# A change to a kernel

A Trainium2 kernel in raw Bass. Each change is traced through the code before it is run; then its result is given, and at the end why.

## The inputs

From the reference program:

~~~python
D_MODEL = 1024
BATCH = 1
SEQ = 512
DEPTH = 1
CHUNK = 64
N_MEM = 256
EPS = 1e-6
A_HEADS = 16
A_KV_HEADS = 2
A_HEAD_DIM = 64
A_GROUP = A_HEADS // A_KV_HEADS
WINDOW = 128
WIN_CHUNKS = WINDOW // CHUNK
KEY_SPAN = WIN_CHUNKS * CHUNK
REL_BUCKETS = 32
REL_MAX_DIST = WINDOW
X_HEADS = 4
X_HEAD_DIM = 128
POOL_WINDOWS = (2, 4, 8, 16)
POOL_GROUPS = len(POOL_WINDOWS)
POOL_GROUP_DIM = 128
POOL_WIDTH = POOL_GROUPS * POOL_GROUP_DIM
N_BRANCH = 3
D_FF = -(-8 * D_MODEL // 768) * 256
A_Q = A_HEADS * A_HEAD_DIM
A_KV = A_KV_HEADS * A_HEAD_DIM
X_Q = X_HEADS * X_HEAD_DIM
IN_COLS = A_Q + 2 * A_KV + X_Q + POOL_WIDTH + N_BRANCH * D_MODEL
kernel_name = "hybrid_swa_sink_pool_memxattn_block"
_drawn_inputs = setup_inputs
def setup_inputs(seed: int = 0) -> dict:
    key = jax.random.key(seed)
    ks = jax.random.split(key, 24)
    f32 = jnp.float32
    def nrm(k, shape, fan_in):
        return jax.random.normal(k, shape, f32) * (fan_in ** -0.5)
    def gain(k, shape):
        return jnp.ones(shape, f32) + 0.02 * jax.random.normal(k, shape, f32)
    L = DEPTH
    return {
        "x": jax.random.normal(ks[0], (BATCH, SEQ, D_MODEL), f32),
        "mem": jax.random.normal(ks[1], (BATCH, N_MEM, D_MODEL), f32),
        "norm_mix_pre": gain(ks[2], (L, D_MODEL)),
        "norm_mix_post": gain(ks[3], (L, D_MODEL)),
        "norm_mem": gain(ks[4], (L, D_MODEL)),
        "w_in": nrm(ks[5], (L, D_MODEL, IN_COLS), D_MODEL),
        "rel_bias": 0.1 * jax.random.normal(ks[6], (REL_BUCKETS, A_HEADS), f32),
        "attn_sinks": 0.5 * jax.random.normal(ks[7], (L, A_HEADS), f32),
        "w_mem_kv": nrm(ks[8], (L, D_MODEL, 2 * X_Q), D_MODEL),
        "w_pool_map": nrm(ks[9], (L, POOL_GROUPS, POOL_GROUP_DIM, POOL_GROUP_DIM), POOL_GROUP_DIM),
        "pool_scale": gain(ks[10], (L, POOL_WIDTH)),
        "w_branch_a": nrm(ks[11], (L, A_Q, D_MODEL), A_Q),
        "w_branch_x": nrm(ks[12], (L, X_Q, D_MODEL), X_Q),
        "w_branch_p": nrm(ks[13], (L, POOL_WIDTH, D_MODEL), POOL_WIDTH),
        "w_out": nrm(ks[14], (L, D_MODEL, D_MODEL), D_MODEL),
        "norm_ffn_pre": gain(ks[15], (L, D_MODEL)),
        "norm_ffn_post": gain(ks[16], (L, D_MODEL)),
        "w_ffn_gate": nrm(ks[17], (L, D_MODEL, D_FF), D_MODEL),
        "w_ffn_up": nrm(ks[18], (L, D_MODEL, D_FF), D_MODEL),
        "w_ffn_down": nrm(ks[19], (L, D_FF, D_MODEL), D_FF),
    }
def setup_inputs(seed=0):
    import zlib
    import numpy as np
    out = dict(_drawn_inputs(seed))
    spreads = {}
    factors = {'norm_mix_pre': 3.073,
     'norm_mix_post': 3.653,
     'norm_mem': 8.0,
     'rel_bias': 14.997,
     'attn_sinks': 64.0,
     'pool_scale': 9.841,
     'norm_ffn_pre': 3.447,
     'norm_ffn_post': 51.976}
    for name, (base, spread) in spreads.items():
        noise = np.random.default_rng([zlib.crc32(name.encode()), seed]).standard_normal(out[name].shape)
        drawn = base * np.exp(spread * noise) if base else spread * noise
        out[name] = __import__('jax').numpy.asarray(drawn.astype(out[name].dtype))
    for name, factor in factors.items():
        out[name] = (out[name] * factor).astype(out[name].dtype)
    return out
~~~

## The kernel

This version passes the check below. Parts that the changes do not touch are left out, as marked.

~~~python
import math
from contextlib import ExitStack
import numpy as np
import concourse.bass as bass
from concourse import mybir
F32 = mybir.dt.float32
F32R = mybir.dt.float32r
BF16 = mybir.dt.bfloat16
ALU = mybir.AluOpType
ACT = mybir.ActivationFunctionType
AX_X = mybir.AxisListType.X
P = 128
SEQ, D, N_MEM = 512, 1024, 256
TT, MT, KT = SEQ // P, N_MEM // P, D // P
CHUNK = 64
NC_ = SEQ // CHUNK
A_HEADS, HD, GROUPS = 16, 64, 2
KEYS = 2 * CHUNK
X_HEADS = 4
POOL_WINDOWS = (2, 4, 8, 16)
PAD = 16
# ... lines 22 to 30 left out
PIN_COL = QX_COL + X_HEADS * P
GATE_COL = PIN_COL + 4 * P
A_UNITS = GROUPS * NC_ // 2
X_UNITS = X_HEADS
# ... lines 35 to 52 left out
    large = exact + (np.log(np.maximum(n, 1) / exact) / np.log(KEYS / exact) * (nb - exact)).astype(np.int32)
    ids = (rel > 0) * nb + np.where(n < exact, n, np.minimum(large, nb - 1))
    cuts = [0] + [i for i in range(1, len(ids)) if ids[i] != ids[i - 1]] + [len(ids)]
    return [(a, b, int(ids[a])) for a, b in zip(cuts, cuts[1:])]
def products():
# ... lines 58 to 64 stand in the diff
    steps += [[("pin", g)] for g in range(4)]
    def gates(jp):
        return [[("gate", 6 * jp + 2 * b + i)] for b in range(3) for i in range(2)]
    def merge(jp):
        a = [[("a", 2 * jp)], [("a", 2 * jp + 1)]]
        return a + [[("p", j), ("x", j)] for j in (2 * jp, 2 * jp + 1)]
    steps += gates(0) + gates(1)
    steps += merge(0) + gates(2) + merge(1) + gates(3) + merge(2) + merge(3)
    steps[MEM_SUM].append(("mem_sum", 0))
    steps[MEM_SUM + 2].append(("mem_scale", 0))
    first = steps.index([("pin", 0)])
    for g in range(4):
        steps[first + 3 + 2 * g].append(("map", g))
    n = len(steps)
    stream = [("step", s) for s in range(n)]
    for c, at in ((1, n - 2), (0, n - 6)):
        stream[at:at] = [("out", 2 * c), ("out", 2 * c + 1)]
    stream += [("out", k) for k in range(4, KT)]
    stream += [("ffn", e) for e in range(4)]
    stream += [("down", k) for k in range(FT)]
    return steps, stream
def encoder_block(nc, x, x_t, mem_t, g_mix_pre, g_mix_post, g_mem, w_in, rel_bias, sinks, w_mem_kv, w_pool_map,
                  pool_scale, w_branch_a, w_branch_x, w_branch_p, w_out, g_ffn_pre, g_ffn_post,
                  w_gate, w_up, w_down, out):
    steps, stream = plan()
    NS = len(steps)
    tiles = [t for s in steps for t in s]
    tile_no = {t: n for n, t in enumerate(tiles)}
    step_end = np.cumsum([len(s) for s in steps]).tolist()
    at_stream = {g: n for n, g in enumerate(stream)}
    UNIT0 = steps.index([("q", 5)])
    copied_kinds = ("mem", "k", "v", "q", "qx", "pin", "gate")
    copied_no, merged_no = {}, {}
    for t in tiles:
        d = copied_no if t[0] in copied_kinds else merged_no
# ... lines 100 to 102 left out
    def row_bcast(v, n=D):
        return ap(v, 0, [[0, P], [1, n]])
    BASE = 16512
    def sb(name, kb, shape, dt=F32):
# ... lines 107 to 114 stand in the diff
    k_dup = sb("k_dup", 96, [P, GROUPS, CHUNK + SEQ])
    v_c = sb("v_c", 100.5, [P, NC_, P])
    raw_early = sb("raw_early", 104.5, [P, 2, 1024])
    bias = sb("bias", 104.5, [P, GROUPS, 4, KEYS])
    mv = sb("mv", 108.5, [P, MT, X_HEADS, P])
# ... lines 120 to 122 left out
    mrg_hi, mrg_lo = sb("mrg_hi", 96, [P, KT, SEQ], F32R), sb("mrg_lo", 112, [P, KT, SEQ], F32R)
    oa_hi, oa_lo = sb("oa_hi", 128, [P, 8, SEQ], F32R), sb("oa_lo", 144, [P, 8, SEQ], F32R)
    xT_in = sb("xT_in", 128, [P, KT, SEQ])
    x_in = sb("x_in", 128, [P, TT, D])
    memT_in = sb("memT_in", 144, [P, KT, N_MEM])
    square0 = sb("square0", 152, [P, D])
    mem_sq = sb("mem_sq", 160, [P, KT, N_MEM])
    diag = sb("diag", 168, [P, MT, P])
    x_diag = sb("x_diag", 170, [P, TT, P])
    x_rows = [sb("x_row", 116.5, [P, SEQ]), sb("x_row_late", 202, [P, SEQ])]
# ... lines 133 to 139 stand in the diff
    qx = sb("qx", 192, [P, X_HEADS, SEQ])
    mk = sb("mk", 200, [P, X_HEADS, N_MEM])
    mixed = [sb(f"mixed{i}", 192 + 2 * i, [P, SEQ]) for i in range(2)]
    part = sb("part", 200, [P, SEQ])
    out_at = [40, 48, 56, 64, 72, 80, 88, 196]
    wo_hi = [sb(f"wo_hi{k}", a, [P, D], F32R) for k, a in enumerate(out_at)]
    wo_lo = [sb(f"wo_lo{k}", a + 4, [P, D], F32R) for k, a in enumerate(out_at)]
    x1 = sb("x1", 128, [P, TT, D])
    g_post_b = sb("g_post_b", 144, [P, D])
    h2 = {}
    for i, b in enumerate(("B11", "B21", "B12", "B22")):
        h2[b] = [sb(f"{b}_{part}", 148 + 8 * i + 4 * m, [P, 4, 2 * P], F32R) for m, part in enumerate(("hi", "lo"))]
    for i, b in enumerate(("T1", "T2", "T3", "T4")):
        h2[b] = [sb(f"{b}_{part}", 40 + 8 * i + 4 * m, [P, 4, 2 * P], F32R) for m, part in enumerate(("hi", "lo"))]
    y = [sb(f"y{i}", 180 + 4 * i, [P, D]) for i in range(2)]
    g_ffn_pre_b = sb("g_ffn_pre_b", 188, [P, D])
    f = sb("f", 84, [P, FT, SEQ])
    plain = {b: sb(f"{b}_f32", 112 + 4 * i, [P, 4, 2 * P]) for i, b in enumerate(("B11", "B21", "B12", "B22"))}
    plain |= {b: sb(f"{b}_f32", 96 + 4 * i, [P, 4, 2 * P]) for i, b in enumerate(("T1", "T2", "T3", "T4"))}
    sums = [sb("sum_odd", 180, [P, 4, 2 * P]), sb("sum_even", 184, [P, 4, 2 * P])]
    op_at = [72, 76, 80, 16, 20, 24, 28]
    op_slot = [[sb(f"op{i}_{part}", a, [P, 4, 2 * P], F32R) for a, part in zip(at, ("hi", "lo"))]
               for i, at in enumerate(((72, 76), (80, 192), (16, 20), (24, 28)))]
    up_out, gate_out = sb("up_out", 32, [P, 2, SEQ]), sb("gate_out", 36, [P, 2, SEQ])
    kept = {u: sb(u, 196 + 2 * n, [P, 2, 2 * P]) for n, u in enumerate(("U1", "U2", "U3"))}
    y_post = [sb(f"y_post{i}", 32 + 4 * i, [P, D]) for i in range(2)]
    down_at = [180, 188, 148, 156, 48, 40, 56, 64, 172]
    ND = len(down_at)
    wd_hi = [sb(f"wd_hi{k}", a, [P, D], F32R) for k, a in enumerate(down_at)]
# ... lines 169 to 175 left out
    ident = sb("ident", 206, [P, P])
# ... lines 177 to 190 left out
    rstd = small("rstd", [P, 20])
# ... lines 192 to 199 left out
    NORM_X, NORM_MIX, NORM_POST, NORM_MEM = 0, TT, 3 * TT, 4 * TT
    norm_parts = [1] * NORM_MIX + [2, 1] * TT + [2] * TT
    norm_part = [sum(norm_parts[:n]) for n in range(len(norm_parts))]
    with ExitStack() as ctx:
        pair = [ctx.enter_context(nc.psum_tensor(f"pair{i}", [P, 2, SEQ], F32)) for i in range(4)]
        def bk(i):
            return pair[i // 2][:, i % 2, :]
        def row_bank(t, h):
            return bk(2 * PAIR_OF[t] + h)
# ... lines 209 to 211 left out
        for n, t in enumerate(tiles):
            step = next(i for i, end in enumerate(step_end) if n < end)
            free = 3 if UNIT0 - 2 <= step <= UNIT0 + 2 * UNITS + 1 else 4
            last = {b: m for m, b in enumerate(bank_of)}
            b = min(range(free), key=lambda i: last.get(i, -1))
            bank_of.append(b)
            bank_before[n] = last.get(b)
        last_in_o_bank = max(n for n, b in enumerate(bank_of) if b == O_BANK and n < step_end[UNIT0])
        first_in_o_bank = min(n for n, b in enumerate(bank_of) if b == O_BANK and n >= step_end[UNIT0])
# ... lines 221 to 227 stand in the diff
        x_diag_ready, x_scaled, x_row_ready = (sem(n) for n in ("x_diag_ready", "x_scaled", "x_row_ready"))
        x_again = [sem(f"x_again{i}") for i in range(TT)]
        gain_loaded = {n: sem(f"gain_{n}") for n in ("mem", "pre", "post", "ffn_pre", "ffn_post")}
        rel_loaded, rel_built, rel_saved, bias_loaded = (sem(n) for n in ("rel_loaded", "rel_built", "rel_saved", "bias_loaded"))
        smalls_loaded = sem("smalls_loaded")
        consts_ready, pads_ready, warmed = sem("consts_ready"), sem("pads_ready"), sem("warmed")
        ones_ready = sem("ones_ready")
        pool_chain, vec_chain = sem("pool_chain"), sem("vec_chain")
        weights_hi, weights_split = sem("weights_hi"), sem("weights_split")
        half_in, half_hi, half_split = sem("half_in"), sem("half_hi"), sem("half_split")
        mem_hi_done, mem_split = sem("mem_hi_done"), sem("mem_split")
        mem_squared, mem_summed, mem_rstd_ready, diag_ready = (sem(n) for n in ("mem_squared", "mem_summed", "mem_rstd_ready", "diag_ready"))
        squares_summed, rstd_ready = sem("squares_summed"), sem("rstd_ready")
        rows_normed, rows_turned, turned_hi, turned_split = (sem(n) for n in ("rows_normed", "rows_turned", "turned_hi", "turned_split"))
# ... lines 242 to 247 stand in the diff
        out_full, rows_gained, x1_ready = sem("out_full"), sem("rows_gained"), sem("x1_ready")
        ffn_full, silu_ready, f_ready, f_hi_done, f_split = (sem(n) for n in ("ffn_full", "silu_ready", "f_ready", "f_hi_done", "f_split"))
        plain_ready, t_hi_done, t_split = sem("plain_ready"), sem("t_hi_done"), sem("t_split")
        block_in = {b: sem(f"{b}_in") for b in ("A11", "A12", "A21", "A22")}
        sums_ready = sem("sums_ready")
        ops_hi, ops_split, product_done = sem("ops_hi"), sem("ops_split"), sem("product_done")
        kept_ready, blocks_out, silu_done = sem("kept_ready"), sem("blocks_out"), sem("silu_done")
        down_used, down_full, result_ready, stored = (sem(n) for n in ("down_used", "down_full", "result_ready", "stored"))
# ... lines 256 to 260 left out
        def chunk_halves(first):
# ... lines 262 to 267 left out
            else:
                t, i = steps[n][0]
                if t == "p":
                    return [v[:, :, P * i:P * i + 2 * P] for v in (wp_v, wx_v)]
                if t == "mem":
# ... lines 273 to 275 left out
                elif t == "gate":
                    v, col = w_in_v, GATE_COL + D * (i % 6 // 2) + 2 * P * (i // 6)
# ... lines 278 to 282 left out
        def raw_view(s):
            r = raw_of(s // 2)
            if stream[s][0] in ("out", "down"):
                return r[:, s % 2, :]
            return r[:, :, :].rearrange("p a (k c) -> p (a k) c", c=2 * P)[:, :, P * (s % 2):P * (s % 2) + P]
        def split_at(s):
            kind, n = stream[s]
            if kind == "step":
                return w_hi[n % 3][:, :, :], w_lo[n % 3][:, :, :]
            if kind == "ffn":
                return w_hi[n % 4][:, :, :], w_lo[n % 4][:, :, :]
            if kind == "out":
                return wo_hi[n][:, :], wo_lo[n][:, :]
            return wd_hi[n % ND][:, :], wd_lo[n % ND][:, :]
# ... lines 297 to 303 stand in the diff
                eng.wait_ge(tile_full, len(tiles))
                eng.wait_ge(mrg_split, KT)
            elif kind == "ffn" and n < 3:
                eng.wait_ge(tile_full, len(tiles))
            elif kind == "ffn" and n == 3:
                eng.wait_ge(out_full, TT)
            elif kind == "down" and n < 2:
                if n == 0:
                    eng.wait_ge(ops_split, OPS * PAIRS)
                else:
                    eng.wait_ge(product_done, OPS * (PAIRS - 1) + 6)
            elif kind == "down" and n < ND:
                eng.wait_ge(product_done, OPS * (PAIRS - 1) + n - 1)
# ... lines 317 to 323 stand in the diff
            elif s % 2 == 0:
                eng.wait_ge(raw_in[s // 2 % 2], raw_count(s // 2))
            wait_split_free(eng, s)
            eng.activation(split_at(s)[0], raw_view(s), ACT.Copy).then_inc(weights_hi, 1)
        def split_lo(eng, s):
            eng.wait_ge(weights_hi, s + 1)
            hi, lo = split_at(s)
            eng.tensor_tensor(lo, raw_view(s), hi.bitcast(F32), ALU.subtract).then_inc(weights_split, 1)
        def stream_upto(step):
            return at_stream[("step", min(step + 2, NS - 1))] + 1
# ... lines 334 to 337 left out
        def unit_at(step, phase):
            u, r = divmod(step - UNIT0, 2)
            return u if r == phase and 0 <= u < UNITS else None
        def o_at(u, hi):
            kind, a, b = unit_of(u)
            if kind == "a":
                at = 2 * CHUNK * b
                v = (oa_hi if hi else oa_lo)[:, 4 * a:4 * a + 4, at:at + 2 * CHUNK]
                return v.rearrange("p j (c t) -> p c j t", c=2)
            return (ox_hi if hi else ox_lo)[:, a, :]
        def o_psum(u):
            v = bk(O_BANK)
            return v.rearrange("p (c j t) -> p c j t", c=2, j=4) if u < A_UNITS else v
        def turned_at(e, hi):
            return (hT_hi if hi else hT_lo)[:, e, :]
        def as4(v):
            return v.rearrange("p (j q) -> p j q", j=4)
# ... lines 355 to 361 stand in the diff
            return raw[i][:, :, :].rearrange("p a (k c) -> p (a k) c", c=2 * P)
        def block_of(name):
            if name[0] == "S":
                return sums[(int(name[1]) + 1) % 2][:, :, :]
# ... lines 366 to 375 left out
        def h2_at(t, h, hi):
            return h2[f"B{h + 1}{t // 2 + 1}"][0 if hi else 1][:, :, P * (t % 2):P * (t % 2) + P]
        block = ctx.enter_context(nc.Block())
        @block.sync
        def _(sp):
            chunks = len(stream) // 2
            def load_half(c, h, signal):
                src, dst = chunk_halves(stream[2 * c])[h], raw_of(c)[:, h, :]
                if len(src.shape) == 3:
                    dst = dst.rearrange("p (k n) -> p k n", k=4)
                sp.dma_start(dst, src).then_inc(signal, 16)
            def load_chunk(c):
# ... lines 388 to 394 stand in the diff
            for h, signal in enumerate((half_in, raw_in[0])):
                sp.dma_start(memT_in[:, 4 * h:4 * h + 4, :], mem_t[:, 4 * h:4 * h + 4, :]).then_inc(mem_loaded[h], 16)
                load_half(0, h, signal)
            load_chunk(1)
# ... lines 399 to 409 left out
            sp.wait_ge(turned_split, KT)
# ... lines 411 to 416 left out
            for i in range(4 * GROUPS):
# ... lines 418 to 421 left out
                g, pr = divmod(i, 4)
# ... lines 423 to 429 left out
            sp.wait_ge(tile_full, len(tiles))
# ... lines 431 to 441 left out
            sp.wait_ge(weights_split, FFN0 + 2)
            load_block("A11", 1)
            load_block("A12", 1)
            sp.wait_ge(weights_split, FFN0 + 4)
# ... lines 446 to 458 left out
            for c in range(first_down, chunks):
# ... lines 460 to 463 left out
                else:
                    sp.wait_ge(weights_split, 2 * c - 2)
# ... lines 466 to 473 left out
        def _(pool):
            pool.memset(ident[:, :], 0.0).then_inc(pool_chain, 1)
            pool.memset(ones[:, :], 1.0).then_inc(ones_ready, 1)
            pool.memset(inv_d[:, :], 1.0 / D).then_inc(ones_ready, 1)
# ... lines 478 to 503 left out
            for m in range(MT):
                c = NORM_MEM + m
                pool.tensor_tensor(rstd[:, c:c + 1], meansq[:, c:c + 1], minus_half[:, :], ALU.pow).then_inc(mem_rstd_ready, 1)
            pool.wait_ge(rows_turned, E_V - KT)
# ... lines 508 to 510 left out
            for g, w in enumerate(POOL_WINDOWS):
                src = pooled[g % 2]
                pool.wait_ge(tile_copied, copied_no[("pin", g)])
                if g >= 1:
                    pool.wait_ge(tile_full, tile_no[("map", g - 1)] + 1)
# ... lines 516 to 523 left out
                pool.tensor_tensor(diff[:, PAD:], diff[:, PAD:], src[:, PAD:], ALU.subtract).then_inc(pool_diff_ready, 1)
# ... lines 525 to 527 left out
            pool.wait_ge(rows_turned, E_V - KT + 2 * TT)
            for t in (1, 2):
                pool.wait_ge(turned_split, E_V + 2 * t + 2)
# ... lines 531 to 539 left out
        def _(act):
# ... lines 541 to 549 left out
            def x_hi(e):
                act.activation(turned_at(e, True), xT_in[:, e, :], ACT.Copy, scale=g_pre_c[:, e:e + 1]).then_inc(turned_hi, 1)
            def probsT_copy(u):
                act.wait_ge(probs_turned, u + 1)
                act.activation(probs[:, :, :], turned[:, :, :].rearrange("p a (b k) -> p (a b) k", b=4), ACT.Copy)\
                   .then_inc(probsT_ready, 1)
            def exps(u):
# ... lines 557 to 563 left out
                else:
                    flat = probs[:, :, :].rearrange("p (t m) k -> p t (m k)", t=4)
                    for i in range(4):
                        at = N_MEM * (i % 2)
                        ins = act.activation(flat[:, i, :], scores[:, i // 2, at:at + N_MEM], ACT.Exp,
                                             bias=neg_max[:, i:i + 1], scale=HD_SCALE, accum_out=row_sum[:, i:i + 1])
                    ins.then_inc(exps_done, 1)
            def o_hi(u):
                act.wait_ge(o_full, u + 1)
                act.activation(o_at(u, True), o_psum(u), ACT.Copy).then_inc(o_hi_done, 1)
            def take(t):
                kind, i = t
                n = tile_no[t]
# ... lines 577 to 583 stand in the diff
            def sigmoids(j):
                for b in range(3):
                    i = 6 * (j // 2) + 2 * b + j % 2
                    act.wait_ge(tile_copied, copied_no[("gate", i)])
                    v = gates[:, i % 12, :]
                    act.activation(v, v, ACT.Sigmoid).then_inc(sigmoid_ready, 1)
            def merged_hi(j):
                act.wait_ge(mixed_ready, j + 1)
                act.activation(mrg_hi[:, j, :], mixed[j % 2][:, :], ACT.Copy).then_inc(mrg_hi_done, 1)
            act.wait_ge(gain_loaded["mem"], 16)
            for h, (loaded, n, done_hi) in enumerate(((half_in, 16, half_hi), (raw_in[0], 16, weights_hi))):
                act.wait_ge(mem_loaded[h], 16)
                for k in range(4 * h, 4 * h + 4):
                    act.activation(memT_hi[:, k, :], memT_in[:, k, :], ACT.Copy, scale=g_mem_c[:, k:k + 1])\
                       .then_inc(mem_hi_done, 1)
                act.wait_ge(loaded, n)
# ... lines 600 to 606 stand in the diff
                if s >= 2 and steps[s - 2][0][0] == "p":
                    merged_hi(steps[s - 2][0][1])
                while done < stream_upto(s):
                    split_hi(act, done)
                    done += 1
                if unit_at(s, 1) is not None:
                    probsT_copy(unit_at(s, 1))
                if s >= 1:
                    for t in steps[s - 1]:
                        if t[0] in ("mem", "map"):
# ... lines 617 to 633 left out
                if steps[s][0][0] == "a":
                    sigmoids(steps[s][0][1])
            for j in (KT - 2, KT - 1):
                merged_hi(j)
            def h2_hi(t):
                for h in range(2):
                    act.wait_ge(rows_turned, E_V - KT + 2 * t + h + 1)
# ... lines 641 to 657 left out
            def operand_hi(j, m):
# ... lines 659 to 663 left out
                act.activation(op_slot[m % 4][0][:, :, :], op_source(m), ACT.Copy).then_inc(ops_hi, 1)
            def t_hi(b, n):
                act.wait_ge(plain_ready, n)
                act.activation(h2[b][0][:, :, :], plain[b][:, :, :], ACT.Copy).then_inc(t_hi_done, 1)
            def plain_copy(t):
                act.wait_ge(out_full, TT)
                for h in range(2):
                    act.wait_ge(turned_split, E_V + 2 * t + h + 1)
                    act.activation(plain[f"B{h + 1}{t // 2 + 1}"][:, :, P * (t % 2):P * (t % 2) + P], as4(row_bank(t, h)),
                                   ACT.Copy).then_inc(plain_ready, 1)
            def keep(u):
                act.activation(kept[u][:, :, :], both("A"), ACT.Copy).then_inc(kept_ready, 1)
# ... lines 676 to 678 left out
            def down_f_hi(k):
# ... lines 680 to 684 left out
                act.activation(df_hi[k % NF][:, :], f[:, k, :], ACT.Copy).then_inc(f_hi_done, 1)
# ... lines 686 to 698 left out
            act.activation(gate_out[:, 0, :], bk(2), ACT.Silu).then_inc(silu_ready, 1)
            act.wait_ge(ffn_full, 4)
            act.activation(gate_out[:, 1, :], bk(3), ACT.Silu).then_inc(silu_ready, 1)
# ... lines 702 to 744 left out
        def _(dve):
# ... lines 746 to 750 left out
            def norm_rows(dst, src, n, gain):
                dve.wait_ge(rstd_ready, n + 1)
                dve.scalar_tensor_tensor(out=dst, in0=src, scalar=rstd[:, n:n + 1], in1=gain, op0=ALU.mult,
                                         op1=ALU.mult).then_inc(rows_normed, 1)
            def x_lo(e):
                dve.wait_ge(turned_hi, e + 1)
                dve.scalar_tensor_tensor(out=turned_at(e, False), in0=xT_in[:, e, :], scalar=g_pre_c[:, e:e + 1],
                                         in1=turned_at(e, True).bitcast(F32), op0=ALU.mult, op1=ALU.subtract)\
                   .then_inc(turned_split, 1)
            def scaled_take(t):
# ... lines 761 to 763 left out
                dve.wait_ge(tile_full, n + 1)
                if kind == "k":
                    dve.wait_ge(tile_copied, copied_no[("mem", 7)])
# ... lines 767 to 771 left out
                    ins.then_inc(tile_copied, 1)
                    return
                if kind == "v":
                    dst = vT[:, CHUNK:]
                elif kind == "q":
                    dst = q[:, i // 2, :, i % 2, :]
                    src, row = (v[:, :].rearrange("p (c t) -> p c t", c=NC_) for v in (src, row))
                elif kind == "qx":
                    dst = qx[:, i, :]
                elif kind == "pin":
                    if i >= 2:
                        dve.wait_ge(pool_diff_ready, i - 1)
                    dve.wait_ge(rows_turned, E_V - KT)
                    dst = pooled[i % 2][:, PAD:]
                else:
                    if i >= 12:
                        dve.wait_ge(mrg_split, 2 * (i // 6) - 2)
                    dst = gates[:, i % 12, :]
                if kind != "q":
                    src, row = src[:, :], row[:, :]
                dve.tensor_tensor(dst, src, row, ALU.mult).then_inc(tile_copied, 1)
# ... lines 793 to 796 left out
            def maxima(u):
                kind, a, b = unit_of(u)
                dve.wait_ge(scores_full, u + 1)
                if kind == "a":
# ... lines 801 to 806 left out
                    for c in range(2):
                        dve.scalar_tensor_tensor(out=probs[:, 4 * c:4 * c + 4, :].rearrange("p (a b) k -> p a (b k)", a=2),
                                                 in0=scores[:, :, 2 * KEYS * c:2 * KEYS * c + 2 * KEYS], scalar=A_SCALE,
                                                 in1=bias[:, a, :, :].rearrange("p (a b) k -> p a (b k)", a=2),
                                                 op0=ALU.mult, op1=ALU.add).then_inc(scores_read, 1)
# ... lines 812 to 818 left out
                    dve.tensor_scalar(neg_max[:, :], row_max[:, :], -1.0, None, ALU.mult).then_inc(neg_max_ready, 1)
# ... lines 820 to 845 left out
            def merge(t):
# ... lines 847 to 850 left out
                dve.wait_ge(tile_full, n + 1)
# ... lines 852 to 854 left out
                dst = mixed[j % 2] if kind == "a" else part
                dve.tensor_tensor(dst[:, :], bk(bank_of[n]), gate, ALU.mult).then_inc(tile_merged, 1)
# ... lines 857 to 868 left out
            def mem_evicted(t):
# ... lines 870 to 872 left out
                dve.wait_ge(tile_full, n + 1)
                if kind == "mem_sum":
                    c = NORM_MEM
                    dve.tensor_scalar(meansq[:, c:c + MT], src[:, 0:MT], 1.0, EPS, ALU.mult, ALU.add).then_inc(tile_merged, 1)
                else:
                    dve.wait_ge(tile_copied, copied_no[("mem", X_HEADS - 1)])
                    scale = ap(src, 0, [list(src.ap[0]), [0, X_HEADS], [1, N_MEM]])
                    dve.tensor_tensor(mk[:, :, :], mk[:, :, :], scale, ALU.mult).then_inc(tile_merged, 1)
# ... lines 881 to 889 left out
            def mem_diagonal():
                for m in range(MT):
                    dve.wait_ge(mem_rstd_ready, m + 1)
                    dve.tensor_scalar(diag[:, m, :], ident[:, :], rstd[:, NORM_MEM + m:NORM_MEM + m + 1], None, ALU.mult)\
                       .then_inc(diag_ready, 1)
            dve.wait_ge(gain_loaded["mem"], 16)
            for h, (hi_done, signal) in enumerate(((half_hi, half_split), (weights_hi, weights_split))):
                for k in range(4 * h, 4 * h + 4):
                    dve.wait_ge(mem_hi_done, k + 1)
                    dve.scalar_tensor_tensor(out=memT_lo[:, k, :], in0=memT_in[:, k, :], scalar=g_mem_c[:, k:k + 1],
                                             in1=memT_hi[:, k, :].bitcast(F32), op0=ALU.mult, op1=ALU.subtract)\
                       .then_inc(mem_split, 1)
                ks = slice(4 * h, 4 * h + 4)
                for i in range(2):
                    dve.wait_ge(hi_done, i + 1)
# ... lines 905 to 911 stand in the diff
                if s >= 2 and steps[s - 2][0][0] == "p":
                    merged_lo(steps[s - 2][0][1])
                if unit_at(s, 0) is not None:
                    maxima(unit_at(s, 0))
                if unit_at(s, 1) is not None:
                    normalise(unit_at(s, 1))
                while done < stream_upto(s):
                    split_lo(dve, done)
                    done += 1
# ... lines 921 to 925 left out
                if s == X_SCALE:
                    for t in range(TT):
                        dve.wait_ge(rstd_ready, NORM_X + t + 1)
                        dve.tensor_scalar(x_diag[:, t, :], ident[:, :], rstd[:, NORM_X + t:NORM_X + t + 1], None, ALU.mult)\
                           .then_inc(x_diag_ready, 1)
                if s == X_SCALE + 1:
                    dve.wait_ge(x_scaled, 1)
                    dve.tensor_copy(x_rows[0][:, :], bk(SCALE_BANK)).then_inc(x_row_ready, 1)
# ... lines 934 to 939 left out
                if s >= 1:
                    for t in steps[s - 1]:
                        if t in copied_no and t[0] not in ("mem", "k"):
# ... lines 943 to 953 left out
                if s == 1:
                    dve.wait_ge(rel_loaded, 16)
                    ranges = bucket_ranges()
                    for n, (a, b, bucket) in enumerate(ranges):
                        ins = dve.tensor_copy(rel_row[:, a:b], relT[:, bucket:bucket + 1].to_broadcast([A_HEADS, b - a]))
                        if n == len(ranges) - 1:
                            ins = dve.memset(rel_row[:, b:192], 0.0)
                    ins.then_inc(rel_built, 1)
# ... lines 962 to 974 stand in the diff
                merged_lo(j)
            def gained(t, h, n, number, y=y):
                dve.wait_ge(squares_summed, norm_part[n] + h + 1)
                dve.tensor_tensor(y[t % 2][:, 512 * h:512 * h + 512], row_bank(t, h),
                                  g_post_b[:, 512 * h:512 * h + 512], ALU.mult).then_inc(rows_gained, 1)
                dve.wait_ge(rows_gained, number)
            def add_rows(t, n, lo, hi, y=y):
                return dve.scalar_tensor_tensor(out=x1[:, t, lo:hi], in0=y[t % 2][:, lo:hi], scalar=rstd[:, n:n + 1],
                                                in1=x1[:, t, lo:hi], op0=ALU.mult, op1=ALU.add)
            def h2_lo(t):
                for h in range(2):
                    dve.wait_ge(turned_hi, E_X + 2 * t + h + 1)
                    dve.tensor_tensor(h2_at(t, h, False), as4(row_bank(t, h)), h2_at(t, h, True).bitcast(F32),
                                      ALU.subtract).then_inc(turned_split, 1)
            while done < at_stream[("ffn", 0)]:
                split_lo(dve, done)
                done += 1
            dve.wait_ge(gain_loaded["post"], 16)
            dve.wait_ge(gain_loaded["ffn_pre"], 16)
            for t in range(TT):
# ... lines 995 to 997 left out
                if t >= 2:
                    dve.wait_ge(rows_turned, E_V - KT + 2 * t - 2)
# ... lines 1000 to 1002 left out
                add_rows(t, NORM_MIX + 2 * t, 0, D).then_inc(x1_ready, 1)
# ... lines 1004 to 1007 left out
            def operand_lo(j, m):
                hi, lo = op_slot[m % 4]
                dve.wait_ge(ops_hi, op_number(j, m))
                dve.tensor_tensor(lo[:, :, :], op_source(m), hi[:, :, :].bitcast(F32), ALU.subtract).then_inc(ops_split, 1)
# ... lines 1012 to 1028 left out
            def t_lo(b, number):
                hi, lo = h2[b]
                dve.wait_ge(t_hi_done, number)
                dve.tensor_tensor(lo[:, :, :], plain[b][:, :, :], hi[:, :, :].bitcast(F32), ALU.subtract).then_inc(t_split, 1)
            def first_f(i):
                dve.wait_ge(silu_ready, i + 1)
                dve.tensor_tensor(f[:, i, :], gate_out[:, i, :], bk(i), ALU.mult).then_inc(f_ready, 1)
# ... lines 1036 to 1038 left out
            def f_out(j):
                dve.wait_ge(silu_done, j)
                dve.tensor_tensor(f_pair(j), up_out[:, :, :], gate_out[:, :, :], ALU.mult).then_inc(f_ready, 2)
# ... lines 1042 to 1118 left out
        def _(pe):
            def three(dst, whi, wlo, xhi, xlo, first, last, swap=False, onto=False):
                pairs = [(whi, xhi), (whi, xlo), (wlo, xhi)]
                if swap:
                    pairs = [(xhi, whi), (xhi, wlo), (xlo, whi)]
                for n, (a, b) in enumerate(pairs):
                    ins = pe.matmul(dst, a, b, start=first and n == 0, stop=last and n == 2,
                                    skip_group_check=onto)
                return ins
            def turn_to(dst, src):
                for i in range(4):
                    ins = pe.transpose(dst[:, P * i:P * i + P], src[:, P * i:P * i + P], ident[:, :])
                ins.then_inc(rows_turned, 1)
            def tile(t, s, midway=None):
                kind, i = t
                n = tile_no[t]
                dst = bk(bank_of[n])
                if n == first_in_o_bank:
                    pe.wait_ge(o_split, UNITS)
                elif bank_before[n] is not None:
                    before = tiles[bank_before[n]]
                    if before in copied_no:
                        pe.wait_ge(tile_copied, copied_no[before])
                    else:
                        pe.wait_ge(tile_merged, merged_no[before])
                if kind == "map":
                    pe.wait_ge(pool_diff_ready, i + 1)
                    pe.matmul(dst, w_map[:, i, :], diff_at(i)[:, PAD:], start=True, stop=True).then_inc(tile_full, 1)
                    return
                if kind == "mem_sum":
                    pe.wait_ge(mem_summed, 1)
                    for m in range(MT):
                        ins = pe.matmul(dst[:, m:m + 1], mem_sq[:, 0, P * m:P * m + P], inv_d[:, :], start=True, stop=True)
                    ins.then_inc(tile_full, 1)
                    return
                if kind == "mem_scale":
                    pe.wait_ge(diag_ready, MT)
                    for m in range(MT):
                        ins = pe.matmul(dst[:, P * m:P * m + P], ones[:, :], diag[:, m, :], start=True, stop=True)
# ... lines 1158 to 1164 stand in the diff
                    xhi, xlo = {"a": (oa_hi, oa_lo), "p": (op_hi, op_lo), "x": (ox_hi, ox_lo)}[kind]
                else:
                    xhi, xlo = hT_hi, hT_lo
                if kind == "a":
                    pe.wait_ge(o_split, A_UNITS)
                if kind == "p":
                    pe.wait_ge(tile_merged, merged_no[("map", 3)])
                if kind == "x":
# ... lines 1173 to 1178 stand in the diff
                    ins = three(dst, whi[:, k, :], wlo[:, k, :], xhi[:, kx, :], xlo[:, kx, :],
                                k == ks[0], k == ks[-1])
                    if midway and k == ks[5 * len(ks) // 8 - 1]:
                        midway()
                ins.then_inc(tile_full, 1)
            def first_tiles():
                for h, signal in enumerate((half_split, weights_split)):
                    for i in range(2):
                        pe.wait_ge(signal, i + 1)
                        for k in range(4 * h, 4 * h + 4):
                            if i == 0:
                                pe.wait_ge(mem_split, k + 1)
                            ins = three(bk(i)[:, 0:N_MEM], w_hi[i][:, k, :], w_lo[i][:, k, :], memT_hi[:, k, :],
                                        memT_lo[:, k, :], k == 0, k == KT - 1)
                        if h == 1:
                            ins.then_inc(tile_full, 1)
            def unit_scores(u):
# ... lines 1196 to 1198 left out
                else:
                    pe.wait_ge(turned_split, E_V)
                if u > A_UNITS:
                    pe.wait_ge(exps_done, u)
                if kind == "a":
                    pe.wait_ge(tile_copied, copied_no[("q", 4 * a + 3)])
                    for n in range(8):
                        c, j, half = n // 4, n // 2 % 2, n % 2
                        pr, lo = 2 * half + j, 64 * half
                        at, ch = KEYS * (2 * c + pr % 2), 2 * b + c
                        ins = pe.matmul(scores[:, pr // 2, at:at + KEYS],
                                        q[lo:lo + 64, 2 * a + pr % 2, ch, :, :].rearrange("p j t -> p (j t)"),
                                        k_dup[lo:lo + 64, a, CHUNK * ch:CHUNK * ch + KEYS], start=True, stop=True)
                else:
                    pe.wait_ge(tile_copied, copied_no[("qx", a)])
                    pe.wait_ge(tile_merged, merged_no[("mem_scale", 0)])
                    for i in range(4):
                        at = N_MEM * (i % 2)
                        ins = pe.matmul(scores[:, i // 2, at:at + N_MEM], qx[:, a, P * i:P * i + P], mk[:, a, :],
                                        start=True, stop=True)
                ins.then_inc(scores_full, 1)
            def unit_turn(u):
# ... lines 1221 to 1223 left out
                for i in range(8):
                    at = i if u < A_UNITS else 4 * (i % 2) + i // 2
                    ins = pe.transpose(turned[:, at // 4, P * (at % 4):P * (at % 4) + P], probs[:, i, :], ident[:, :])
                ins.then_inc(probs_turned, 1)
            def unit_out(u):
# ... lines 1229 to 1232 left out
                else:
                    pe.wait_ge(tile_copied, copied_no[tiles[last_in_o_bank]])
                if kind == "a":
                    for c in range(2):
                        for half in range(2):
                            i = 4 * c + 2 * half
                            ins = pe.matmul(bk(O_BANK)[64 * half:64 * half + 64, 2 * P * c:2 * P * c + 2 * P],
# ... lines 1240 to 1245 stand in the diff
                ins.then_inc(o_full, 1)
            def warm_up(n, bank):
                for _ in range(n):
                    pe.transpose(bk(bank)[:, 0:P], ident[:, :], ident[:, :])
# ... lines 1250 to 1253 left out
            for s in range(2, NS):
# ... lines 1255 to 1259 left out
                for t in steps[s]:
                    tile(t, s, midway)
                    midway = None
                if s == X_SCALE:
                    for t in range(TT):
                        pe.wait_ge(x_diag_ready, t + 1)
                        ins = pe.matmul(bk(SCALE_BANK)[:, P * t:P * t + P], ones[:, :], x_diag[:, t, :], start=True, stop=True)
                    ins.then_inc(x_scaled, 1)
# ... lines 1268 to 1278 stand in the diff
                            c = 4 * half + i
                            ins = pe.transpose(bk(4 + e % 4)[:, P * i:P * i + P], vT[:, CHUNK * c:CHUNK * c + P], ident[:, :])
                        ins.then_inc(rows_turned, 1)
            def turn_h2(t):
# ... lines 1283 to 1285 left out
            for t in range(TT):
                if t == 1:
                    pe.wait_ge(tile_merged, merged_no[tiles[-1]])
                for k in range(KT):
                    if t == 0:
                        pe.wait_ge(weights_split, at_stream[("out", k)] + 1)
                        pe.wait_ge(mrg_split, k + 1)
                    for h in range(2):
                        ins = three(row_bank(t, h), wo_hi[k][:, 512 * h:512 * h + 512], wo_lo[k][:, 512 * h:512 * h + 512],
                                    mrg_hi[:, k, P * t:P * t + P], mrg_lo[:, k, P * t:P * t + P],
                                    k == 0, k == KT - 1, swap=True)
# ... lines 1297 to 1299 left out
            def ffn_part(e, half):
                for k in range(KT):
                    xhi, xlo = h2[f"B{k // 4 + 1}{half + 1}"]
                    ins = three(bk(e)[:, 2 * P * half:2 * P * half + 2 * P], w_hi[e][:, k, :], w_lo[e][:, k, :],
                                xhi[:, k % 4, :], xlo[:, k % 4, :], k == 0, k == KT - 1)
                return ins
            for i in range(4):
                if i == 3:
                    turn_h2(TT - 1)
                pe.wait_ge(weights_split, FFN0 + i + 1)
                pe.wait_ge(turned_split, E_V + (4 if i < 2 else 6))
                ffn_part(i, 0)
            pe.wait_ge(turned_split, E_V + 8)
# ... lines 1313 to 1355 left out
            for k in range(FT - TAIL):
                pe.wait_ge(weights_split, at_stream[("down", k)] + 1)
# ... lines 1358 to 1365 left out
            for t in range(TT):
                for h in range(2):
                    for k in range(FT - TAIL, FT):
                        if t == 0 and h == 0:
                            pe.wait_ge(weights_split, at_stream[("down", k)] + 1)
# ... lines 1371 to 1405 left out
~~~

## The check

Each version is built for the chip and then run in the instruction-level simulator with its race detector on. The run must end, and the outputs must be finite and agree with the reference within bounds. A version can fail by a data race, a semaphore race, a deadlock, NaN or inf, wrong values, a read of memory that it has not written, or a refusal by the build. The simulator fills memory that was never written with NaN and refuses most reads of bytes that still belong to an earlier tile.

## Change 1, to the kernel above

~~~diff
--- before.py
+++ after.py
@@ -58,7 +58,7 @@
     return [("P1", "A11", "B11", "A"), ("P2", "A12", "B21", "B"), ("P6", "S2", "T2", "A"), ("P5", "S1", "T1", "C"),
             ("P7", "S3", "T3", "A"), ("P4", "A22", "T4", "D"), ("P3", "S4", "B22", "C")]
 def plan():
-    steps = [[("mem", h)] for h in (4, 5, 6, 7, 0, 1, 2, 3)]
+    steps = [[("mem", h)] for h in range(8)]
     steps += [[("k", 0)], [("v", 0)]]
     steps += [[("q", j)] for j in range(8)]
     steps += [[("qx", h)] for h in range(X_HEADS)]
@@ -107,8 +107,9 @@
         return nc.alloc_sbuf_tensor_at(name, shape, dt, offset=BASE + int(kb * KB))
     raw = [sb(f"raw{i}", 8 * i, [P, 2, 1024]) for i in range(2)]
     narrow_at = [16, 24, 32, 196]
-    w_hi = [sb(f"w_hi{i}", a, [P, 8, P], F32R) for i, a in enumerate(narrow_at)]
-    w_lo = [sb(f"w_lo{i}", a + 4, [P, 8, P], F32R) for i, a in enumerate(narrow_at)]
+    w_ring = sb("w_ring", narrow_at[0], [P, 3, 2, 8, P], F32R)
+    w_hi = [w_ring[:, i, 0, :, :] for i in range(3)] + [sb("w_hi3", narrow_at[3], [P, 8, P], F32R)]
+    w_lo = [w_ring[:, i, 1, :, :] for i in range(3)] + [sb("w_lo3", narrow_at[3] + 4, [P, 8, P], F32R)]
     hT_hi, hT_lo = sb("hT_hi", 40, [P, KT, SEQ], F32R), sb("hT_lo", 56, [P, KT, SEQ], F32R)
     memT_hi, memT_lo = sb("memT_hi", 72, [P, KT, N_MEM], F32R), sb("memT_lo", 80, [P, KT, N_MEM], F32R)
     gates = sb("gates", 72, [P, 12, SEQ])
@@ -133,7 +134,7 @@
     q = sb("q", 160, [P, 4, NC_, 2, CHUNK])
     ox_hi, ox_lo = sb("ox_hi", 160, [P, 4, SEQ], F32R), sb("ox_lo", 168, [P, 4, SEQ], F32R)
     op_hi, op_lo = sb("op_hi", 176, [P, 4, SEQ], F32R), sb("op_lo", 184, [P, 4, SEQ], F32R)
-    mvT = sb("mvT", 176, [P, X_HEADS, N_MEM])
+    mv_raw = sb("mv_raw", 176, [P, MT, X_HEADS, P])
     rel_row = sb("rel_row", 180, [A_HEADS, 192])
     bias_back = sb("bias_back", 184, [P, GROUPS, 4, KEYS])
     relT = sb("relT", 181, [A_HEADS, REL_BUCKETS])
@@ -221,7 +222,7 @@
         def sem(name):
             return ctx.enter_context(nc.semaphore(name))
         raw_in = [sem(f"raw_in{i}") for i in range(2)]
-        early_in = sem("early_in")
+        early_in, second_in = sem("early_in"), sem("second_in")
         mem_loaded = [sem(f"mem_loaded{i}") for i in range(2)]
         x_loaded = [sem(f"x_loaded{i}") for i in range(TT)]
         xT_loaded = [sem(f"xT_loaded{i}") for i in range(4)]
@@ -242,6 +243,7 @@
         tile_full, tile_copied, tile_merged = sem("tile_full"), sem("tile_copied"), sem("tile_merged")
         scores_full, scores_read, neg_max_ready, exps_done = (sem(n) for n in ("scores_full", "scores_read", "neg_max_ready", "exps_done"))
         probs_ready, probs_turned, probsT_ready = (sem(n) for n in ("probs_ready", "probs_turned", "probsT_ready"))
+        mv_ready = sem("mv_ready")
         o_full, o_hi_done, o_split = sem("o_full"), sem("o_hi_done"), sem("o_split")
         pool_diff_ready, map_hi_done = sem("pool_diff_ready"), sem("map_hi_done")
         sigmoid_ready, mixed_ready, mrg_hi_done, mrg_split = (sem(n) for n in ("sigmoid_ready", "mixed_ready", "mrg_hi_done", "mrg_split"))
@@ -297,7 +299,7 @@
         def wait_split_free(eng, s):
             kind, n = stream[s]
             if kind == "step" and n >= 3:
-                eng.wait_ge(tile_full, step_end[n - 3])
+                eng.wait_ge(tile_full, step_end[n - 3 + (n - 3 in MV_FIRST)])
             elif kind == "out" and n < 4:
                 eng.wait_ge(tile_full, tile_no[("gate", 23)] + 1)
             elif kind == "out":
@@ -317,7 +319,7 @@
             elif kind == "down":
                 eng.wait_ge(down_used, n - ND + 1)
         def raw_count(c):
-            return 32 * (c // 2 + 1) - (0 if c % 2 else 16 if c == 0 else 48)
+            return 32 * (c // 2 + 1) - (16 if c < 2 or c % 2 else 48)
         def split_hi(eng, s):
             if s == 4:
                 eng.wait_ge(early_in, 32)
@@ -355,7 +357,8 @@
         tile_step = {t: i for i, group in enumerate(steps) for t in group}
         ROW_MOVES, SCALE_BANK = 40, 6
         E_X = KT
-        E_MV, E_V = E_X + 2, E_X + 4
+        E_MV, E_V = E_X, E_X + 2
+        MV_FIRST = (4, 6)
         FFN0 = at_stream[("ffn", 0)]
         UP, GATE = FFN0 // 2 % 2, 1 - FFN0 // 2 % 2
         def whole_chunk(i):
@@ -388,7 +391,7 @@
                 if c >= 3:
                     sp.wait_ge(weights_split, 2 if c == 4 else 2 * c - 2)
                 for h in range(2):
-                    load_half(c, h, early_in if c == 2 else raw_in[c % 2])
+                    load_half(c, h, early_in if c == 2 else second_in if c == 1 and h == 0 else raw_in[c % 2])
             def load_x(i):
                 sp.dma_start(xT_in[:, 2 * i:2 * i + 2, :], x_t[:, 2 * i:2 * i + 2, :]).then_inc(xT_loaded[i], 16)
             sp.dma_start(g_mem_c[:, :], g_mem).then_inc(gain_loaded["mem"], 16)
@@ -577,7 +580,8 @@
                 src = bk(bank_of[n])
                 act.wait_ge(tile_full, n + 1)
                 if kind == "mem":
-                    dst = mk[:, i, :] if i < X_HEADS else mvT[:, i - X_HEADS, :]
+                    c, m = divmod(i - X_HEADS, 2)
+                    dst = mk[:, i, :] if i < X_HEADS else mv_raw[:, m, 2 * c:2 * c + 2, :].rearrange("p h d -> p (h d)")
                     act.activation(dst, src[:, 0:N_MEM], ACT.Copy).then_inc(tile_copied, 1)
                 elif kind == "map":
                     act.activation(op_hi[:, i, :], src, ACT.Copy, scale=scale_p[:, i:i + 1]).then_inc(map_hi_done, 1)
@@ -600,7 +604,11 @@
                 ks = slice(4 * h, 4 * h + 4)
                 for i in range(2):
                     act.activation(split_at(i)[0][:, ks, :], raw_view(i)[:, ks, :], ACT.Copy).then_inc(done_hi, 1)
-            done = 2
+            act.wait_ge(second_in, 16)
+            act.activation(split_at(2)[0][:, 0:4, :], raw_view(2)[:, 0:4, :], ACT.Copy).then_inc(half_hi, 1)
+            act.wait_ge(raw_in[1], 16)
+            act.activation(split_at(2)[0][:, 4:8, :], raw_view(2)[:, 4:8, :], ACT.Copy).then_inc(weights_hi, 1)
+            done = 3
             for s in range(NS):
                 if unit_at(s - 2, 0) is not None:
                     o_hi(unit_at(s - 2, 0))
@@ -905,7 +913,12 @@
                     hi, lo = split_at(i)
                     dve.tensor_tensor(lo[:, ks, :], raw_view(i)[:, ks, :], hi[:, ks, :].bitcast(F32), ALU.subtract)\
                        .then_inc(signal, 1)
-            done = 2
+            hi, lo = split_at(2)
+            for ks, hi_done, n, signal in ((slice(0, 4), half_hi, 3, half_split), (slice(4, 8), weights_hi, 3, weights_split)):
+                dve.wait_ge(hi_done, n)
+                dve.tensor_tensor(lo[:, ks, :], raw_view(2)[:, ks, :], hi[:, ks, :].bitcast(F32), ALU.subtract)\
+                   .then_inc(signal, 1)
+            done = 3
             for s in range(NS):
                 if unit_at(s - 2, 0) is not None:
                     o_lo(unit_at(s - 2, 0))
@@ -962,13 +975,13 @@
                 if s == 11:
                     for e in range(E_X, E_V):
                         dve.wait_ge(rows_turned, e + 1 - KT)
-                        if e < E_MV:
-                            c = NORM_MEM + e - E_X
-                            ins = dve.tensor_scalar(mv[:, e - E_X, :, :], as4(bk(4 + e % 4)), rstd[:, c:c + 1], None,
-                                                    ALU.mult)
-                        else:
-                            ins = dve.tensor_copy(v_c[:, 4 * (e - E_MV):4 * (e - E_MV) + 4, :], as4(bk(4 + e % 4)))
-                        ins.then_inc(turned_split, 1)
+                        dve.tensor_copy(v_c[:, 4 * (e - E_MV):4 * (e - E_MV) + 4, :], as4(bk(4 + e % 4)))\
+                           .then_inc(turned_split, 1)
+                    dve.wait_ge(tile_copied, copied_no[("mem", 7)])
+                    for m in range(MT):
+                        c = NORM_MEM + m
+                        dve.tensor_scalar(mv[:, m, :, :], mv_raw[:, m, :, :], rstd[:, c:c + 1], None, ALU.mult)\
+                           .then_inc(mv_ready, 1)
             for t in steps[NS - 1]:
                 merge(t)
             for j in (KT - 2, KT - 1):
@@ -1158,7 +1171,21 @@
                     ins.then_inc(tile_full, 1)
                     return
                 whi, wlo = w_hi[s % 3], w_lo[s % 3]
-                pe.wait_ge(weights_split, at_stream[("step", s)] + 1)
+                if s == 2:
+                    pe.wait_ge(half_split, 3)
+                else:
+                    pe.wait_ge(weights_split, at_stream[("step", s)] + 1)
+                if kind == "mem" and i >= X_HEADS:
+                    m = i % 2
+                    pe.wait_ge(weights_split, at_stream[("step", s - m)] + 2)
+                    slot = (s - m) % 3
+                    w = w_ring[:, slot:slot + 2, :, :, :]
+                    for k in range(KT):
+                        ins = three(dst[:, 0:2 * P], w[:, :, 0, k, :], w[:, :, 1, k, :],
+                                    memT_hi[:, k, P * m:P * m + P], memT_lo[:, k, P * m:P * m + P],
+                                    k == 0, k == KT - 1, swap=True)
+                    ins.then_inc(tile_full, 1)
+                    return
                 if kind == "mem":
                     xhi, xlo, dst = memT_hi, memT_lo, dst[:, 0:N_MEM]
                 elif kind in ("a", "p", "x"):
@@ -1173,6 +1200,8 @@
                     pe.wait_ge(o_split, UNITS)
                 ks = {"p": range(4), "x": range(4, 8)}.get(kind, range(8))
                 for k in ks:
+                    if s == 2 and k == 4:
+                        pe.wait_ge(weights_split, 3)
                     kx = k - 4 if kind == "x" else k
                     if kind == "k":
                         pe.wait_ge(turned_split, k + 1)
@@ -1240,6 +1269,7 @@
                                             v_c[:, 2 * b + c, 64 * a:64 * a + 64], probs[:, i:i + 2, :],
                                             start=True, stop=True)
                 else:
+                    pe.wait_ge(mv_ready, MT)
                     for m in range(MT):
                         ins = pe.matmul(bk(O_BANK), mv[:, m, a, :], probs[:, 4 * m:4 * m + 4, :],
                                         start=(m == 0), stop=(m == MT - 1))
@@ -1268,11 +1298,6 @@
                 if s == 10:
                     pe.wait_ge(tile_copied, copied_no[("v", 0)])
                     pe.wait_ge(x_row_ready, 1)
-                    for m in range(MT):
-                        e = E_X + m
-                        for h in range(X_HEADS):
-                            ins = pe.transpose(bk(4 + e % 4)[:, P * h:P * h + P], mvT[:, h, P * m:P * m + P], ident[:, :])
-                        ins.then_inc(rows_turned, 1)
                     for half in range(2):
                         e = E_MV + half
                         for i in range(4):
~~~

### Trace

1. Hunks in order.
- `plan`: mem steps become 0..7 in head order.
- Weights: slots 0-2 become views of `w_ring`, at 16 KiB; slot 3 keeps its place.
- `mvT` becomes `mv_raw`, at 176 KiB.
- New semaphores `second_in` and `mv_ready`.
- `wait_split_free` gains `MV_FIRST`; `raw_count` changes for odd chunks.
- `E_MV, E_V` drop to 8 and 10.
- SP: the first half of chunk 1 signals `second_in`.
- ACT `take`: V goes to `mv_raw`; stream 2 is split in halves on ACT and DVE.
- DVE at `s == 11`: v copies, then `mv` from `mv_raw`.
- PE: half wait at step 2, a swapped V product, a wait on `mv_ready`, and the mv transposes removed.

2. Addresses of the ring. A `[8, P]` fp32 block is 8*128*4 = 4096 bytes. Slot i of `[P, 3, 2, 8, P]` has hi at 16+8i KiB and lo at 20+8i KiB: 16/20, 24/28, 32/36. These are the old addresses, so nothing grows. `w_hi[i]` is now a view, and its uses (`whi[:, k, :]`, `[:, :, :]`) are ordinary slices. `mv_raw` is 2*4*128*4 = 4 KiB, 176 to 180, ending where `rel_row` starts.

3. Does the two-slot view run past the ring? `slot = (s - m) % 3`. Step 4: m=0, slot 1, view 1:3. Step 5: m=1, first step 4, again 1:3. Steps 6 and 7: slot 0, view 0:2. Slot 2 never starts a pair. The slots hold streams 4, 5 and 6, 7. The wait `at_stream[("step", s - m)] + 2` is 6, then 8, so both streams are split.

4. Are the slots overwritten too soon? Stream 7 goes to slot 1, read by steps 4 and 5: `n - 3 = 4` is in `MV_FIRST`, hence `step_end[5]`. Stream 8 (slot 2): `step_end[5]`. Stream 9 (slot 0, read by steps 6 and 7): n-3=6, `step_end[7]`. Stream 10 (slot 1): `step_end[7]`. Streams 5 and 6 wait for steps 2 and 3. DVE's lo write follows the hi write through `weights_hi`. All readers are covered.

5. Can the later waits close a cycle? `stream_upto(s)` is s+3, so ACT meets stream 7 at s=5 and waits there for step 5. PE step 5 needs weights to stream 5, which ACT and DVE finish at s=3. It also needs a bank. Four banks rotate; with no extra tiles, tile 5 follows tile 1, which ACT takes at s=2. Up to two extra mem tiles before it would push the predecessor to tile 3, taken at s=4, still earlier. Stream 9 at s=7 waits for step 7, which needs streams to 7, split at s=5, and a bank copied by ACT no later than s=6 if the preceding tiles are mem tiles.
`step_end` also counts `mem_sum` and `mem_scale`. If `mem_scale` sat in step 5 or 7 and its diagonal came after DVE's split of that trip, the wait would close a loop. The value of `MEM_SUM` and the call of `mem_diagonal` are left out, so this cannot be settled. No printed line forms the cycle.

6. Raw loads. On `raw_in[1]` chunk 1 now adds 16 and chunk 3 adds 32: `raw_count(3) = 64 - 16 = 48`, right. `raw_count(0)` = 16; `raw_count(4)` = 96-48 = 48, from 16 plus 32, with chunk 2 on `early_in`. Both unchanged. Each half of chunk 1 signals a different semaphore, and `raw_in[1]` gets its next DMA only with chunk 3's load, which waits for `weights_split` 4, so full 16 means landed, as the Trainium skill's DMA page asks. Stream 3 carries no wait of its own, but ACT has already waited for `second_in` 16 and `raw_in[1]` 16.

7. Half counts for stream 2. ACT brings `half_hi` to 2, `weights_hi` to 2, then each to 3. DVE waits for 3 on each and brings `half_split` and `weights_split` to 3. The raw view is `(a k)`, so half 0 is k 0..3, matching `0:4`. PE waits `half_split` 3, reads k 0..3, then at `k == 4` waits `weights_split` 3. With `done = 3`, stream 3 is next at s=1, and `weights_hi` 4 fits. Chunk 3 overwrites `raw[1]` only after `weights_split` 4, which follows both halves of stream 2.

8. The V product. `three(..., swap=True)` makes memT the stationary operand (128 columns) and the weights `[P, 2, P]` the moving one, 256 columns. Both are F32R in SBUF. The output is 256 fp32 columns of one bank, within the 512 limit. A two-level moving operand into a flat output also appears with `probs[:, i:i + 2, :]`. First and last flags follow k=0 and k=7, one group at a time per bank.
Output partitions are memory rows of block m; columns are heads 2c and 2c+1. ACT uses `divmod(i - X_HEADS, 2)`: i=4 (0,0), 5 (0,1), 6 (1,0), 7 (1,1), agreeing with PE's `i % 2`. The target `mv_raw[:, m, 2c:2c+2, :]` is 256 contiguous elements. All four calls fill all 1024 elements.
The branch returns without calling `midway`. Printed unit indices start at `UNIT0` = 15, while these are steps 4..7; the lines that set `midway` are left out.

9. Reading `mv_raw`. DVE waits `copied_no[("mem", 7)]`, now 8, and only ACT increments for the first eight: the k copy itself waits for 8. Formerly that wait meant 4; the new order makes it stricter. Could k waiting for 8 hang? ACT takes mem 7 at s=8, after hi splits to stream 10. Chunk 5's load needs `weights_split` 8, reached by DVE at s=5, and PE step 7 needs the same. No cycle.
`rstd[:, c]` is per partition, and partition is the memory row, so the scaling is right. DVE's wait for it lies in `mem_diagonal`, and the removed code read the same column at this same place.

10. Reuse around `mv`. It lies at 108.5 to 112.5, under `raw_early` (104.5 to 112.5). DVE finished the lo splits of streams 4 and 5 at s=3, each behind `weights_hi`, so ACT's reads are over too. The x units wait `mv_ready` 2, incremented once per m. Later `op_hi` covers 176: its write follows `map`, which follows `pool_diff_ready` and `tile_copied` of `pin`, incremented on DVE after the `mv` reads. VectorE is strict FIFO per the Trainium skill's tensor engine page, so that chain orders it.

11. Turn counts. `rows_turned` now gets two from s=10: DVE waits 1 and 2, and `E_V - KT` is 2. `turned_split` reaches 8+2 = 10 = `E_V`; the h2 waits are offsets from `E_V`, and `turned_hi` uses the unchanged `E_X`. The v transposes move from banks 6 and 7 to banks 4 and 5 (e=8, 9), which the removed mv transposes used at the same place. The first scores wait `turned_split` `E_V`, so DVE has read them. Bank 6, holding the x row, is still guarded by `x_row_ready`.

12. K tiles come earlier. `mk` is first written at ACT s=1. Printed tenants of 200..204 (`part`, `x_row_late`, the fourth weight slot, `wo_lo7`, `U3`) are late ones. `mem_scale` waits `copied_no[("mem", 3)]` = 4, which covers the four K heads. `first_tiles` now makes K heads 0 and 1 in the old orientation, which `mk` needs.

13. Weighing. The riskiest access is the two-slot weight read, closed by `step_end[n - 3 + (n - 3 in MV_FIRST)]`; its remaining doubt is the unseen place of `mem_scale` (step 5). Counts, layouts and orders otherwise close, and no fault was found in the printed lines. The forecast is a pass.

Verdict before the run: it passes the check (chance of passing: 77 in 100).

### Result

The version passed the check.

## Why change 1 passed

A near version read memory that it had not written, or went out of bounds:

~~~text
RuntimeError: Attempt to read data for sbuf tensor w_pair1_95 (id: 52) accessed memory that's potentially conflicting with
  - w_hi1_52 (line 107, 
~~~

From that version to this one:

~~~diff
--- before.py
+++ after.py
@@ -108,6 +108,7 @@
     raw = [sb(f"raw{i}", 8 * i, [P, 2, 1024]) for i in range(2)]
     narrow_at = [16, 24, 32, 196]
-    w_hi = [sb(f"w_hi{i}", a, [P, 8, P], F32R) for i, a in enumerate(narrow_at)]
-    w_lo = [sb(f"w_lo{i}", a + 4, [P, 8, P], F32R) for i, a in enumerate(narrow_at)]
+    w_ring = sb("w_ring", narrow_at[0], [P, 3, 2, 8, P], F32R)
+    w_hi = [w_ring[:, i, 0, :, :] for i in range(3)] + [sb("w_hi3", narrow_at[3], [P, 8, P], F32R)]
+    w_lo = [w_ring[:, i, 1, :, :] for i in range(3)] + [sb("w_lo3", narrow_at[3] + 4, [P, 8, P], F32R)]
     hT_hi, hT_lo = sb("hT_hi", 40, [P, KT, SEQ], F32R), sb("hT_lo", 56, [P, KT, SEQ], F32R)
     memT_hi, memT_lo = sb("memT_hi", 72, [P, KT, N_MEM], F32R), sb("memT_lo", 80, [P, KT, N_MEM], F32R)
@@ -135,5 +136,4 @@
     op_hi, op_lo = sb("op_hi", 176, [P, 4, SEQ], F32R), sb("op_lo", 184, [P, 4, SEQ], F32R)
     mv_raw = sb("mv_raw", 176, [P, MT, X_HEADS, P])
-    w_pair = [sb(f"w_pair{i}", a, [P, 2, 2 * D], F32R) for i, a in enumerate(narrow_at[:2])]
     rel_row = sb("rel_row", 180, [A_HEADS, 192])
     bias_back = sb("bias_back", 184, [P, GROUPS, 4, KEYS])
@@ -1179,7 +1179,8 @@
                     m = i % 2
                     pe.wait_ge(weights_split, at_stream[("step", s - m)] + 2)
-                    w = w_pair[(s - m) % 3]
+                    slot = (s - m) % 3
+                    w = w_ring[:, slot:slot + 2, :, :, :]
                     for k in range(KT):
-                        ins = three(dst[:, 0:2 * P], w[:, :, P * k:P * k + P], w[:, :, D + P * k:D + P * k + P],
+                        ins = three(dst[:, 0:2 * P], w[:, :, 0, k, :], w[:, :, 1, k, :],
                                     memT_hi[:, k, P * m:P * m + P], memT_lo[:, k, P * m:P * m + P],
                                     k == 0, k == KT - 1, swap=True)
~~~

The riskiest new access is the V product's weight read, which spans two slots in one operand. Both versions address the same bytes. In the near version `w_pair1` began at 24 KiB and held 2*2048*4 = 16 KiB, exactly slots 1 and 2. Step 4, the first pair, picks that tensor, but ACT and DVE had written those bytes as `w_hi` and `w_lo` tensors. The simulator refused: reading `w_pair1_95` "accessed memory that's potentially conflicting with" `w_hi1_52`.

The rule comes from the message and the stated check: the simulator refuses most reads of bytes that another tensor wrote, this weight read among them, and waits do not transfer them to another name.

`w_ring = sb("w_ring", narrow_at[0], [P, 3, 2, 8, P], F32R)` keeps this right. The split targets `w_ring[:, i, 0, :, :]` and `w_ring[:, i, 1, :, :]` and the read `w_ring[:, slot:slot + 2, :, :, :]` are views of one tensor. The starts 1 and 0 stay inside its three slots. The near diff leaves the reuse wait with `MV_FIRST` alone, so that wait was not the missing protection. It is still needed: stream 7 refills slot 1, which steps 4 and 5 both read.

The trace in hindsight. The forecast was right, but the deciding reason was only partly reached. Steps 1 and 2 noted that slots 0 to 2 are views of `w_ring`, and step 3 bounded the span; none said that one shared tensor is what makes the read legal.

Step 13 is false in "closed by `step_end[n - 3 + (n - 3 in MV_FIRST)]`": that line stops early refill, and the near version failed with it unchanged. The read also needs the shared `w_ring`. The other numbers recount: `raw_count(3)` = 48, stream 10 at s=8, `E_V` = 10, `mv` at 108.5 to 112.5.

Steps 5 and 8 rested on left-out lines. The pass settles step 5's possible loop through `mem_scale` in the simulator; step 8's unseen `midway` caused no failure there. A chip was not run.

To carry over. When one operand is widened to span several separately named buffers, check that its bytes were written through the same tensor it reads, besides the addresses and waits. Then check that each slot's refill waits for the last step that reads the pair.
